# Output projection started further ahead of the group norm, Silu of the gate moved behind the final-state store, and more filler matmuls before the expert gather

A Trainium2 kernel in raw Bass, reviewed for correctness before it was run.

## The reference

~~~python
import math
import jax, jax.numpy as jnp
from jax import lax
import numpy as np
D_MODEL = 1024
BATCH = 1
SEQ = 256
DEPTH = 2
DEC_BATCH = 8
DEC_SEQ = 1
PAST_LEN = 2048
PAGE_SIZE = 128
N_EVEN = (DEPTH + 1) // 2
N_ODD = DEPTH // 2
SSD_HEAD_DIM = 64
SSD_HEADS = 16
D_SSD = SSD_HEADS * SSD_HEAD_DIM
SSD_GROUPS = 4
SSD_HEADS_PER_GROUP = SSD_HEADS // SSD_GROUPS
SSD_STATE = 128
SSD_CONV = 4
SSD_CHUNK = 128
SSD_CONV_DIM = D_SSD + 2 * SSD_GROUPS * SSD_STATE
DT_MIN = 0.001
DT_MAX = 0.1
GMLP_CHUNK = 128
GMLP_GROUPS = 8
D_GMLP = D_MODEL
GMLP_GROUP_DIM = D_GMLP // GMLP_GROUPS
IN_DIM = D_SSD + SSD_CONV_DIM + SSD_HEADS + 2 * D_GMLP
MIX_DIM = D_SSD + D_GMLP
D_CONF = D_MODEL
CONF_KERNEL = 31
D_FF = 2816
N_EXPERTS = 8
TOP_K = 2
RMS_EPS = 1e-6
LN_EPS = 1e-5
kernel_name = "hybrid_ssd_gmlp_conformer_moe_step"
def rmsnorm(x, g):
    xf = x.astype(jnp.float32)
    y = xf * lax.rsqrt(jnp.mean(xf * xf, axis=-1, keepdims=True) + RMS_EPS)
    return (y * g.astype(jnp.float32)).astype(x.dtype)
def layernorm(x, g, b):
    xf = x.astype(jnp.float32)
    mu = jnp.mean(xf, axis=-1, keepdims=True)
    var = jnp.mean(jnp.square(xf - mu), axis=-1, keepdims=True)
    y = (xf - mu) * lax.rsqrt(var + LN_EPS) * g.astype(jnp.float32) + b.astype(jnp.float32)
    return y.astype(x.dtype)
def pad_len(a, new_len):
    return jnp.pad(a, [(0, 0), (0, new_len - a.shape[1])] + [(0, 0)] * (a.ndim - 2))
def causal_dwconv(x, buf, w, b):
    xp = jnp.concatenate([buf.astype(x.dtype), x], axis=1)
    y = lax.conv_general_dilated(xp, w[:, None, :].astype(x.dtype), window_strides=(1,), padding='VALID',
                                 dimension_numbers=('NWC', 'WIO', 'NWC'), feature_group_count=x.shape[-1])
    return y + b.astype(x.dtype), xp[:, xp.shape[1] - (w.shape[0] - 1):]
def segsum(a):
    t = a.shape[-1]
    cs = jnp.cumsum(a, axis=-1)
    seg = cs[..., :, None] - cs[..., None, :]
    return jnp.where(jnp.tril(jnp.ones((t, t), dtype=bool)), seg, -jnp.inf)
def ssd_chunked(xdt, a_dt, bm, cm, init_state):
    bsz, L = xdt.shape[:2]
    t = min(L, SSD_CHUNK)
    nc = -(-L // t)
    lp = nc * t
    xc = pad_len(xdt, lp).reshape(bsz, nc, t, SSD_GROUPS, SSD_HEADS_PER_GROUP, SSD_HEAD_DIM)
    ac = pad_len(a_dt, lp).reshape(bsz, nc, t, SSD_GROUPS, SSD_HEADS_PER_GROUP).transpose(0, 3, 4, 1, 2)
    bc = pad_len(bm, lp).reshape(bsz, nc, t, SSD_GROUPS, SSD_STATE)
    cc = pad_len(cm, lp).reshape(bsz, nc, t, SSD_GROUPS, SSD_STATE)
    a_cs = jnp.cumsum(ac, axis=-1)
    decay_in = jnp.exp(segsum(ac))
    cb = jnp.einsum('bclgn,bcsgn->bcgls', cc, bc)
    y_diag = jnp.einsum('bcgls,bgrcls,bcsgrp->bclgrp', cb, decay_in, xc)
    decay_to_end = jnp.exp(a_cs[..., -1:] - a_cs)
    chunk_states = jnp.einsum('bclgn,bgrcl,bclgrp->bcgrpn', bc, decay_to_end, xc)
    chunk_states = jnp.concatenate([init_state[:, None], chunk_states], axis=1)
    a_last = jnp.pad(a_cs[..., -1], [(0, 0), (0, 0), (0, 0), (1, 0)])
    decay_chunk = jnp.exp(segsum(a_last))
    states = jnp.einsum('bgrzc,bcgrpn->bzgrpn', decay_chunk, chunk_states)
    prev_states, final_state = states[:, :-1], states[:, -1]
    y_off = jnp.einsum('bclgn,bcgrpn,bgrcl->bclgrp', cc, prev_states, jnp.exp(a_cs))
    y = (y_diag + y_off).reshape(bsz, lp, SSD_GROUPS, SSD_HEADS_PER_GROUP, SSD_HEAD_DIM)[:, :L]
    return y, final_state
def gated_group_rmsnorm(y, z, g):
    bsz, L, _ = y.shape
    yf = y.astype(jnp.float32) * jax.nn.silu(z.astype(jnp.float32))
    yg = yf.reshape(bsz, L, SSD_GROUPS, D_SSD // SSD_GROUPS)
    yg = yg * lax.rsqrt(jnp.mean(yg * yg, axis=-1, keepdims=True) + RMS_EPS)
    return (yg.reshape(bsz, L, D_SSD) * g.astype(jnp.float32)).astype(z.dtype)
def chunk_gmlp(u, v, ln_g, ln_b, w_s, b_s):
    u = jax.nn.gelu(u)
    v = layernorm(jax.nn.gelu(v), ln_g, ln_b)
    bsz, L, _ = v.shape
    t = min(L, GMLP_CHUNK)
    nc = -(-L // t)
    lp = nc * t
    vp = pad_len(v, lp).reshape(bsz, nc, t, GMLP_GROUPS, GMLP_GROUP_DIM)
    ws = jnp.where(jnp.tril(jnp.ones((t, t), dtype=bool)), w_s[:, :t, :t], 0.0).astype(v.dtype)
    mixed = jnp.einsum('gij,bcjgd->bcigd', ws, vp) + b_s[:, :t].T.astype(v.dtype)[None, None, :, :, None]
    mixed = mixed.reshape(bsz, lp, D_GMLP)[:, :L]
    return u * mixed, v
def swiglu(h, wg, wu, wd):
    return (jax.nn.silu(h @ wg) * (h @ wu)) @ wd
def moe_swiglu(h, router, wg, wu, wd):
    logits = (h @ router).astype(jnp.float32)
    top_v, top_i = lax.top_k(logits, TOP_K)
    gates = jax.nn.softmax(top_v, axis=-1)
    out = jnp.zeros_like(h)
    for e in range(N_EXPERTS):
        gate_e = jnp.sum(jnp.where(top_i == e, gates, 0.0), axis=-1)[..., None].astype(h.dtype)
        out = out + gate_e * swiglu(h, wg[e], wu[e], wd[e])
    return out
def even_mixer(h, ssm_state, conv_buf, p, i):
    bsz, L, _ = h.shape
    f32 = jnp.float32
    proj = h @ p['w_in_even'][i]
    s1 = D_SSD
    s2 = s1 + SSD_CONV_DIM
    s3 = s2 + SSD_HEADS
    s4 = s3 + D_GMLP
    z, xbc, dt_raw, u, v = jnp.split(proj, [s1, s2, s3, s4], axis=-1)
    xbc, new_buf = causal_dwconv(xbc, conv_buf, p['ssd_conv_w'][i], p['ssd_conv_b'][i])
    xbc = jax.nn.silu(xbc)
    xs, bm, cm = jnp.split(xbc, [D_SSD, D_SSD + SSD_GROUPS * SSD_STATE], axis=-1)
    xs = xs.astype(f32).reshape(bsz, L, SSD_GROUPS, SSD_HEADS_PER_GROUP, SSD_HEAD_DIM)
    bm = bm.astype(f32).reshape(bsz, L, SSD_GROUPS, SSD_STATE)
    cm = cm.astype(f32).reshape(bsz, L, SSD_GROUPS, SSD_STATE)
    dt = jax.nn.softplus(dt_raw.astype(f32) + p['ssd_dt_bias'][i].astype(f32))
    dt = dt.reshape(bsz, L, SSD_GROUPS, SSD_HEADS_PER_GROUP)
    a = -jnp.exp(p['ssd_a_log'][i].astype(f32)).reshape(SSD_GROUPS, SSD_HEADS_PER_GROUP)
    init = ssm_state.astype(f32).reshape(bsz, SSD_GROUPS, SSD_HEADS_PER_GROUP, SSD_HEAD_DIM, SSD_STATE)
    y, final = ssd_chunked(xs * dt[..., None], dt * a, bm, cm, init)
    d_skip = p['ssd_d'][i].astype(f32).reshape(SSD_GROUPS, SSD_HEADS_PER_GROUP)[:, :, None]
    y = (y + d_skip * xs).reshape(bsz, L, D_SSD)
    y = gated_group_rmsnorm(y, z, p['ssd_norm'][i])
    g_out, v_rows = chunk_gmlp(u, v, p['gmlp_ln_g'][i], p['gmlp_ln_b'][i], p['gmlp_w_s'][i], p['gmlp_b_s'][i])
    mix = jnp.concatenate([y, g_out], axis=-1) @ p['w_out_even'][i]
    new_state = final.reshape(bsz, SSD_HEADS, SSD_HEAD_DIM, SSD_STATE).astype(ssm_state.dtype)
    return mix, new_state, new_buf.astype(conv_buf.dtype), v_rows
def conformer_conv(h, conv_buf, p, i):
    a = h @ p['conf_w1'][i] + p['conf_b1'][i]
    val, gate = jnp.split(a, 2, axis=-1)
    a = val * jax.nn.sigmoid(gate)
    c, new_buf = causal_dwconv(a, conv_buf, p['conf_dw_w'][i], p['conf_dw_b'][i])
    c = jax.nn.silu(layernorm(c, p['conf_ln_g'][i], p['conf_ln_b'][i]))
    return c @ p['conf_w2'][i] + p['conf_b2'][i], new_buf.astype(conv_buf.dtype)
def trunk(x, ssm_states, ssd_bufs, conf_bufs, p):
    new_ssm, new_ssd_buf, new_conf_buf, v_rows = [], [], [], []
    for layer in range(DEPTH):
        i = layer // 2
        if layer % 2 == 0:
            mix, s, cb, vr = even_mixer(rmsnorm(x, p['norm_mix_even'][i]), ssm_states[i], ssd_bufs[i], p, i)
            new_ssm.append(s)
            new_ssd_buf.append(cb)
            v_rows.append(vr)
            x = x + mix
            x = x + swiglu(rmsnorm(x, p['norm_ffn_even'][i]), p['ffn_w_gate'][i], p['ffn_w_up'][i], p['ffn_w_down'][i])
        else:
            mix, cb = conformer_conv(rmsnorm(x, p['norm_mix_odd'][i]), conf_bufs[i], p, i)
            new_conf_buf.append(cb)
            x = x + mix
            x = x + moe_swiglu(rmsnorm(x, p['norm_ffn_odd'][i]), p['moe_router'][i], p['moe_w_gate'][i],
                               p['moe_w_up'][i], p['moe_w_down'][i])
    y = rmsnorm(x, p['final_norm'])
    return y, jnp.stack(new_ssm), jnp.stack(new_ssd_buf), jnp.stack(new_conf_buf), jnp.stack(v_rows)
def setup_inputs(seed: int = 0) -> dict:
    key = jax.random.key(seed)
    ks = iter(jax.random.split(key, 48))
    def nrm(shape, scale):
        return scale * jax.random.normal(next(ks), shape, jnp.float32)
    def gain(shape):
        return 1.0 + nrm(shape, 0.05)
    dt0 = jnp.exp(jax.random.uniform(next(ks), (N_EVEN, SSD_HEADS), jnp.float32,
                                     minval=math.log(DT_MIN), maxval=math.log(DT_MAX)))
    dt_bias = dt0 + jnp.log(-jnp.expm1(-dt0))
    a_log = jnp.log(jax.random.uniform(next(ks), (N_EVEN, SSD_HEADS), jnp.float32, minval=1.0, maxval=16.0))
    return {
        'x_prompt': nrm((BATCH, SEQ, D_MODEL), 1.0),
        'x_sample': nrm((DEC_BATCH, DEC_SEQ, D_MODEL), 1.0),
        'state_ssm': nrm((N_EVEN, DEC_BATCH, SSD_HEADS, SSD_HEAD_DIM, SSD_STATE), 0.1),
        'state_ssd_conv': nrm((N_EVEN, DEC_BATCH, SSD_CONV - 1, SSD_CONV_DIM), 1.0),
        'state_conf_conv': nrm((N_ODD, DEC_BATCH, CONF_KERNEL - 1, D_CONF), 0.5),
        'norm_mix_even': gain((N_EVEN, D_MODEL)),
        'w_in_even': nrm((N_EVEN, D_MODEL, IN_DIM), D_MODEL ** -0.5),
        'ssd_conv_w': nrm((N_EVEN, SSD_CONV, SSD_CONV_DIM), SSD_CONV ** -0.5),
        'ssd_conv_b': nrm((N_EVEN, SSD_CONV_DIM), 0.02),
        'ssd_dt_bias': dt_bias,
        'ssd_a_log': a_log,
        'ssd_d': gain((N_EVEN, SSD_HEADS)),
        'ssd_norm': gain((N_EVEN, D_SSD)),
        'gmlp_ln_g': gain((N_EVEN, D_GMLP)),
        'gmlp_ln_b': nrm((N_EVEN, D_GMLP), 0.02),
        'gmlp_w_s': nrm((N_EVEN, GMLP_GROUPS, GMLP_CHUNK, GMLP_CHUNK), GMLP_CHUNK ** -0.5),
        'gmlp_b_s': 1.0 + nrm((N_EVEN, GMLP_GROUPS, GMLP_CHUNK), 0.1),
        'w_out_even': nrm((N_EVEN, MIX_DIM, D_MODEL), MIX_DIM ** -0.5),
        'norm_ffn_even': gain((N_EVEN, D_MODEL)),
        'ffn_w_gate': nrm((N_EVEN, D_MODEL, D_FF), D_MODEL ** -0.5),
        'ffn_w_up': nrm((N_EVEN, D_MODEL, D_FF), D_MODEL ** -0.5),
        'ffn_w_down': nrm((N_EVEN, D_FF, D_MODEL), D_FF ** -0.5),
        'norm_mix_odd': gain((N_ODD, D_MODEL)),
        'conf_w1': nrm((N_ODD, D_MODEL, 2 * D_CONF), D_MODEL ** -0.5),
        'conf_b1': nrm((N_ODD, 2 * D_CONF), 0.02),
        'conf_dw_w': nrm((N_ODD, CONF_KERNEL, D_CONF), CONF_KERNEL ** -0.5),
        'conf_dw_b': nrm((N_ODD, D_CONF), 0.02),
        'conf_ln_g': gain((N_ODD, D_CONF)),
        'conf_ln_b': nrm((N_ODD, D_CONF), 0.02),
        'conf_w2': nrm((N_ODD, D_CONF, D_MODEL), D_CONF ** -0.5),
        'conf_b2': nrm((N_ODD, D_MODEL), 0.02),
        'norm_ffn_odd': gain((N_ODD, D_MODEL)),
        'moe_router': nrm((N_ODD, D_MODEL, N_EXPERTS), D_MODEL ** -0.5),
        'moe_w_gate': nrm((N_ODD, N_EXPERTS, D_MODEL, D_FF), D_MODEL ** -0.5),
        'moe_w_up': nrm((N_ODD, N_EXPERTS, D_MODEL, D_FF), D_MODEL ** -0.5),
        'moe_w_down': nrm((N_ODD, N_EXPERTS, D_FF, D_MODEL), D_FF ** -0.5),
        'final_norm': gain((D_MODEL,)),
    }
def reference(x_prompt, x_sample, state_ssm, state_ssd_conv, state_conf_conv,
              norm_mix_even, w_in_even, ssd_conv_w, ssd_conv_b, ssd_dt_bias, ssd_a_log, ssd_d, ssd_norm,
              gmlp_ln_g, gmlp_ln_b, gmlp_w_s, gmlp_b_s, w_out_even,
              norm_ffn_even, ffn_w_gate, ffn_w_up, ffn_w_down,
              norm_mix_odd, conf_w1, conf_b1, conf_dw_w, conf_dw_b, conf_ln_g, conf_ln_b, conf_w2, conf_b2,
              norm_ffn_odd, moe_router, moe_w_gate, moe_w_up, moe_w_down, final_norm):
    p = dict(norm_mix_even=norm_mix_even, w_in_even=w_in_even, ssd_conv_w=ssd_conv_w, ssd_conv_b=ssd_conv_b,
             ssd_dt_bias=ssd_dt_bias, ssd_a_log=ssd_a_log, ssd_d=ssd_d, ssd_norm=ssd_norm,
             gmlp_ln_g=gmlp_ln_g, gmlp_ln_b=gmlp_ln_b, gmlp_w_s=gmlp_w_s, gmlp_b_s=gmlp_b_s,
             w_out_even=w_out_even, norm_ffn_even=norm_ffn_even, ffn_w_gate=ffn_w_gate, ffn_w_up=ffn_w_up,
             ffn_w_down=ffn_w_down, norm_mix_odd=norm_mix_odd, conf_w1=conf_w1, conf_b1=conf_b1,
             conf_dw_w=conf_dw_w, conf_dw_b=conf_dw_b, conf_ln_g=conf_ln_g, conf_ln_b=conf_ln_b,
             conf_w2=conf_w2, conf_b2=conf_b2, norm_ffn_odd=norm_ffn_odd, moe_router=moe_router,
             moe_w_gate=moe_w_gate, moe_w_up=moe_w_up, moe_w_down=moe_w_down, final_norm=final_norm)
    bp = x_prompt.shape[0]
    ssm0 = jnp.zeros((N_EVEN, bp) + state_ssm.shape[2:], state_ssm.dtype)
    ssd_buf0 = jnp.zeros((N_EVEN, bp) + state_ssd_conv.shape[2:], state_ssd_conv.dtype)
    conf_buf0 = jnp.zeros((N_ODD, bp) + state_conf_conv.shape[2:], state_conf_conv.dtype)
    y_prompt, ssm_p, ssd_conv_p, conf_conv_p, _v_prompt = trunk(x_prompt, ssm0, ssd_buf0, conf_buf0, p)
    y_sample, ssm_s, ssd_conv_s, conf_conv_s, gmlp_v_s = trunk(x_sample, state_ssm, state_ssd_conv,
                                                               state_conf_conv, p)
    return (y_prompt, y_sample, ssm_p, ssd_conv_p, conf_conv_p, ssm_s, ssd_conv_s, conf_conv_s, gmlp_v_s)
_drawn_inputs = setup_inputs
def setup_inputs(seed=0):
    import zlib
    import numpy as np
    out = dict(_drawn_inputs(seed))
    spreads = {}
    factors = {'gmlp_ln_b': 2.799, 'conf_ln_b': 3.323}
    for name, (base, spread) in spreads.items():
        noise = np.random.default_rng([zlib.crc32(name.encode()), seed]).standard_normal(out[name].shape)
        drawn = base * np.exp(spread * noise) if base else spread * noise
        out[name] = __import__('jax').numpy.asarray(drawn.astype(out[name].dtype))
    for name, factor in factors.items():
        out[name] = (out[name] * factor).astype(out[name].dtype)
    return out
~~~

## The kernel before

This version passed the check below.

Parts that the change does not touch are left out, as marked.

~~~python
from contextlib import ExitStack
import concourse.bass as bass
from concourse import mybir
F32 = mybir.dt.float32
I32 = mybir.dt.int32
ALU = mybir.AluOpType
ACT = mybir.ActivationFunctionType
AX = mybir.AxisListType
P = 128
D = 1024
DC = D // P
TP = 256
TS = 8
T = TP + TS
BLK = 3
ROWS = (P, P, TS)
XBC = 16
HEADS = 16
HD = 64
GR = 4
NST = 128
FF = 2816
FC = FF // P
EXP = 8
FIRST_EXPERT = 0
SEQ_RANK = (0, 2, 4, 3, 5, 1, 6, 7)
SEQ_CAP = (64, 96, 64, 96, 64, 128, 64, 64)
STATIC = 7
XROUNDS = 4
SCAT = DC // 2
PIECES = 24
RING_PIECES = 12
RING_COLS = 33792
UPS = DC
DOWNS = 2 * DC
SEGS = ((0, 3), (3, 6), (6, 9), (9, 11))
WIDE = [P * (b1 - b0) for b0, b1 in SEGS]
HALF = 11 * P
CUT = 510
GATE_BANKS = {64: (0, 1, 2, 3), 96: (6, 7, 0, 1, 2, 3), P: (0, 1, 2, 6, 7, 3)}
UP_BANKS = {64: (6, 7, 0, 1), 96: (6, 7, 0, 1, 2, 3), P: (0, 1, 2, 6, 7, 3)}
FULLS = {cap: len(banks) - 1 for cap, banks in GATE_BANKS.items()}
HTK = (0, 2, 4, 1, 3, 5)
# ... lines 44 to 59 left out
EXITS = {cap: exits(cap) for cap in (64, 96, P)}
# ... lines 61 to 66 left out
TURNS = {cap: turns(cap) for cap in (64, 96, P)}
TURNS_FIRST = {64: 2, 96: 3, P: 6}
TURNS_OF_DOWN = {64: (1, 2, 3, 4), 96: (3, 4, 5, 6), P: (5, 5, 6, 8)}
# ... lines 70 to 85 left out
COLS, STARTS, LAST_OVER, PIECE_SLOT = piece_table()
EARLY = (7, 0, 1, 6, 8, 2, 3, 4, 5, 9, 10, 11)
EARLY_WAIT = {7: ("cg", 7), 1: ("taps", 4), 6: ("taps", 6), 8: ("taps", 7), 2: ("w2", 3), 4: ("w2", 7), 10: ("ht", 5)}
SLOT_SEMS = ("w_slot0", "mw1", "w_slot1", "w_small0", "w_slot2", "w_small1", "mw6", "w_slot3", "mw8", "w_small2", "mw10",
             "mw11")
KC = 31
PE_CHUNKS = (4, 5, 6, 7)
DVE_CHUNKS = (0, 1, 2, 3)
TAPS_BETWEEN = 15
MEANS_AFTER = ((), (0, 4), (1, 5), (6, 7, 2, 3))
TG = 8
CB = 32
REPL = TP + 4 * (TG - 1)
ITEMS = 1 + EXP * XROUNDS
LOADS = FF // 256
RMS_EPS = 1e-6
LN_EPS = 1e-5
NEG_BIG = -1e30
PARAMS = (("norm_mix_even", 8), ("ssd_conv_b", 16), ("ssd_norm", 8), ("gmlp_ln_g", 8), ("gmlp_ln_b", 8),
          ("norm_ffn_even", 8), ("norm_mix_odd", 8), ("conf_b1", 16), ("conf_dw_b", 8), ("conf_ln_g", 8),
          ("conf_ln_b", 8), ("conf_b2", 8), ("norm_ffn_odd", 8))
COL = {}
for _name, _n in PARAMS:
    COL[_name] = sum(n for _, n in PARAMS[:len(COL)])
PROWS = sum(n for _, n in PARAMS)
COL["ssd_conv_w"] = 128
COL["conf_dw_w"] = 256
def psum_tiles():
# ... lines 114 to 152 left out
    for i in range(9):
        if i < 8:
            add(("z", i), ("z_raw", i + 1))
            add(("cb", i), ("m_ready", i + 1))
            add(("cr", i), *((("seg_ready", 4 * i + 4),) + ((("ecs_ready", i - 3),) if i >= 4 else ())))
# ... lines 158 to 211 left out
USES = bank_uses()
STEP4 = USES[EXP]["start"][0] - USES[EXP - 1]["start"][0]
STEP5 = USES[EXP]["start"][1] - USES[EXP - 1]["start"][1]
EXIT_BASE = [sum(len(EXITS[SEQ_CAP[k]]) for k in range(s)) for s in range(EXP)]
TURN_BASE = [sum(len(TURNS[SEQ_CAP[k]]) for k in range(s)) for s in range(EXP)]
FULL_BASE = [sum(FULLS[SEQ_CAP[k]] for k in range(s)) for s in range(EXP)]
XEXITS, XTURNS, XFULLS = len(EXITS[SEQ_CAP[STATIC]]), len(TURNS[SEQ_CAP[STATIC]]), FULLS[SEQ_CAP[STATIC]]
def build(nc, i, o):
    TILES = psum_tiles()
    NUM = {name: n for n, (name, _) in enumerate(TILES)}
    RING = 7
    ctx = ExitStack()
    with ctx:
        def sb(name, cols, dt=F32, parts=P):
            return ctx.enter_context(nc.sbuf_tensor(name, [parts, cols], dt))
        sems = {}
        def sem(name):
            if name not in sems:
                sems[name] = ctx.enter_context(nc.semaphore(name))
# ... lines 231 to 244 left out
        XT = XTt[:, :].rearrange("p (c t) -> p c t", c=DC)
        H = Ht[:, :].rearrange("p (c t) -> p c t", c=DC)
# ... lines 247 to 265 left out
        GV = reg(8496, DC * T).rearrange("p (c t) -> p c t", c=DC)
# ... lines 267 to 284 left out
        Z = mix[:, 0:DC, :]
        U = mix[:, DC:XBC, :]
# ... lines 287 to 311 left out
        bcd = nc.dram_tensor("sample_rows", [TS, 1024], F32).ap()
        BCS = [BCr[:, :, 0:512], BCr[:, :, 512:1024], scr(0, 1024).rearrange("p (s n) -> p s n", s=2),
               big[:, 24576:25600].rearrange("p (s n) -> p s n", s=2)]
        BC_OF = (0, 1, 3, 2, 0, 1, 0, 3)
        BC_FREE = {4: 1, 5: 2, 6: 5, 7: 3}
        BC_ALL = [16 * BC_OF.count(n) for n in range(4)]
        BC_COUNT = [16 * (BC_OF[:k].count(BC_OF[k]) + 1) for k in range(TS)]
        HT = reg(0, FC * T).rearrange("p (f t) -> p f t", f=FC)
        NPE = len(PE_CHUNKS)
# ... lines 321 to 331 left out
        CC = reg(CA0 + 8240, DC * T).rearrange("p (c t) -> p c t", c=DC)
# ... lines 333 to 338 left out
        spread = [nc.dram_tensor(f"spread{n}", [P, REPL + 3], F32).ap() for n in range(NPE)]
# ... lines 340 to 345 left out
        hT32 = hTt[:, HALF:HALF + 2 * WIDE[0]].rearrange("p (y b h r j) -> p y b h r j", y=2, h=2, r=2, j=32)
        accT = reg(8704, DC * T).rearrange("p (c t) -> p c t", c=DC)
        yout = both[:, 0:BLK * D].rearrange("p (k d) -> p k d", k=BLK)
        ysb = reg(11776, 1024)
# ... lines 350 to 354 left out
        L = rt[:, 0:24]
# ... lines 356 to 371 left out
        NT = EXP + EXP * XROUNDS + 2
# ... lines 373 to 389 left out
        LAST_BANK = ((1, 3), (0, 2), (7, 5))
# ... lines 391 to 398 left out
        hrows = nc.dram_tensor("hrows", [T, D], F32).ap()
        psum = [ctx.enter_context(nc.psum_tensor(f"ps{b}", [P, 512], F32)) for b in range(8)]
        STAT = psum[7]
# ... lines 402 to 410 left out
        NSM = len(small_steps)
        NBIG = len(big_steps)
        LAST_TILE = [("xbc", 4 * k + 3) for k in range(4)] + [(x, 4 * k + 3) for x in "vuz" for k in range(2)]
# ... lines 414 to 417 left out
        DMAS = {"in": 1, "out": 1, "ffn": 2, "down": 1, "conf1": 2, "conf2": 1}
        STEP = {}
# ... lines 420 to 425 left out
        REP_SEMS = [(f"w_small{n}", arrived[f"w_small{n}"]) for n in range(3)] + [(f"copied{n}", BC_ALL[n]) for n in (2, 3)]
        for n in range(3):
            arrived[f"w_small{n}"] += 64
        PIECE_SEMS = [(name, arrived.get(name, 0)) for name in SLOT_SEMS]
# ... lines 430 to 697 left out
        def _(act):
# ... lines 699 to 703 left out
            def square(k, c, SQ):
                if k == 0:
                    act.wait_ge(sem("xT_ready"), 6)
                else:
                    act.wait_ge(sem("res_ready"), 8 * (k - 1) + c + 1)
                a.activation(SQ[:, c, :], (accT if k == 3 else XT)[:, c, :], ACT.Square).then_inc(sem("sq_ready"), 1)
            def load_root_table():
                a.activation(eps[:, 2:3], eps[:, 0:1], ACT.Sqrt)
# ... lines 712 to 728 left out
            for c in range(XBC + 2):
# ... lines 730 to 735 left out
                if c >= 2:
                    act.wait_ge(sem("conv_ready"), c - 1)
                    a.activation(xc[:, c - 2, 0:TP], xc[:, c - 2, 0:TP], ACT.Silu).then_inc(sem("xc_ready"), 1)
            act.wait_ge(sem("convs_ready"), 1)
            a.activation(xc[:, :, TP:T], xc[:, :, TP:T], ACT.Silu).then_inc(sem("xc_ready"), 1)
            act.wait_ge(sem("dt_raw"), 2)
            a.activation(dtm, dtx, ACT.Abs).then_inc(sem("dt_act"), 1)
# ... lines 743 to 760 left out
                if k >= 4:
                    act.wait_ge(sem("sy_mul"), BC_FREE[k])
                act.dma_start(BCS[BC_OF[k]], bcd[k:k + 1, :].rearrange("a (s n) -> a s n", s=2).broadcast_to(
                    [P, 2, 512])).then_inc(sem(f"copied{BC_OF[k]}"), 16)
            for c in range(DC):
                filled(act, ("v", c))
                a.activation(GV[:, c, :], tile(("v", c))[:, 0:T], ACT.Gelu_apprx_tanh).then_inc(sem("gv_ready"), 1)
                if c == 2:
                    for k in range(4):
                        sample_bc(k)
                if c == 1:
                    for k in range(2):
                        filled(act, ("sBC", k))
                        a.activation(sBC[:, 512 * k:512 * (k + 1)], tile(("sBC", k))[0:TS, :], ACT.Copy).then_inc(
                            sem("sbc_ready"), 1)
                    act.wait_ge(sem("sbc_ready"), 2)
                    act.dma_start(bcd, sBC).then_inc(sem("bcd_stored"), 16)
            for k in range(DC):
                filled(act, ("u", k))
                a.activation(U[:, k, :], tile(("u", k))[:, 0:T], ACT.Gelu_apprx_tanh).then_inc(sem("u_ready"), 1)
                if k in (1, 4):
                    part = ("lnv_mean_part", "lnv_var_part")[k // 4]
                    act.wait_ge(sem("stat_full"), STATS.index(part) + 1)
                    a.activation(SQ1[:, 0, :], STAT[:, 0:T], ACT.Copy, scale=1.0 / 32).then_inc(sem("stat_read"), 1)
                if k in (1, 2, 6, 7):
                    sample_bc((1, 2, 6, 7).index(k) + 4)
                if k == 3:
                    for c in range(DC):
                        act.wait_ge(sem("gv_cent"), c + 1)
                        a.activation(SQ1[:, c, :], GV[:, c, :], ACT.Square).then_inc(sem("vsq_ready"), 1)
                if k == 4:
                    load_root_table()
                    root("lnv_var", 1)
            act.wait_ge(sem("tot_ready"), 2)
            a.activation(wend, wend, ACT.Exp).then_inc(sem("wend_ready"), 1)
            a.activation(wfin, wfin, ACT.Exp).then_inc(sem("wend_ready"), 1)
            for q in range(2):
                filled(act, ("Btok", q))
                a.activation(Btok[:, q, :], tile(("Btok", q))[:, :], ACT.Copy).then_inc(sem("btok_ready"), 1)
            for k in range(2):
                filled(act, ("vrow", k))
                a.activation(vrows[:, 512 * k:512 * (k + 1)], tile(("vrow", k))[0:TS, :], ACT.Copy).then_inc(
                    sem("vrow_ready"), 1)
            act.wait_ge(sem("vrow_ready"), 2)
            act.dma_start(o["gmlp_v"][0].rearrange("b s d -> (b s) d"), vrows).then_inc(sem("side_stored"), 16)
            for k in range(4):
                filled(act, ("vtok", k))
                a.activation(vtok[:, k // 2, 512 * (k % 2):512 * (k % 2) + 512], tile(("vtok", k))[:, :],
                             ACT.Copy).then_inc(sem("vtok_ready"), 1)
            for k in range(2):
                filled(act, ("prevT", k))
                a.activation(prevT[:, 512 * k:512 * (k + 1)], tile(("prevT", k))[:, :], ACT.Copy).then_inc(
                    sem("prevT_ready"), 1)
            for k in range(8):
                filled(act, ("z", k))
                a.activation(Z[:, k, :], tile(("z", k))[:, 0:T], ACT.Copy).then_inc(sem("z_raw"), 1)
                act.wait_ge(sem("seg_ready"), 4 * k + 4)
                a.activation(dec[:, k % 2], dec[:, k % 2], ACT.Exp).then_inc(sem("dec_ready"), 1)
                if k >= 4:
                    if k >= 6:
                        act.wait_ge(sem("cs_scaled"), k - 5)
                    a.activation(ecs[:, k % 2], tile(("cr", k))[:, :].rearrange("p (r l) -> p r l", r=4),
                                 ACT.Exp).then_inc(sem("ecs_ready"), 1)
            act.wait_ge(sem("z_raw"), 8)
            a.activation(Z, Z, ACT.Silu).then_inc(sem("z_raw"), 1)
            for k in range(2):
                filled(act, ("fst", k))
                a.activation(fsto[:, 512 * k:512 * (k + 1)], tile(("fst", k))[:, :], ACT.Copy).then_inc(
                    sem("fst_ready"), 1)
            act.wait_ge(sem("fst_ready"), 2)
            act.dma_start(o["ssm_prompt"][0, 0].rearrange("(c r) p n -> (r p) c n", r=2),
                          fsto.rearrange("p (c n) -> p c n", c=DC)).then_inc(sem("side_stored"), 16)
            load_root_table()
            for c in range(DC):
                act.wait_ge(sem("gated"), c + 1)
                a.activation(SQ1[:, c, :], Z[:, c, :], ACT.Square).then_inc(sem("gsq_ready"), 1)
            for g in range(GR):
                filled(act, ("gn", g))
                if g >= 2:
                    act.wait_ge(sem("yn_ready"), 2 * g - 2)
                a.activation((rstd, muS)[g % 2][:, :], tile(("gn", g))[:, 0:T], ACT.Sqrt, scale=1.0 / 256,
                             bias=eps[:, 0:1]).then_inc(sem("gn_read"), 1)
            for c in range(DC):
                square(1, c, SQ2)
            root("norm1", 0)
            crd = i["state_conf_conv"][0].rearrange("(s b) k d -> (b k) s d", s=2)
            for b in range(4):
                act.wait_ge(sem(f"st_stored{b}"), 32)
            act.dma_start(ccr[0:120], crd).then_inc(sem("ccr_loaded"), 16)
            for f in range(FC):
                act.wait_ge(sem("fg_scaled"), f + 1)
                a.activation(siluG[:, f % 2, :], siluG[:, f % 2, :], ACT.Silu).then_inc(sem("fg_ready"), 1)
            for k in range(4):
                filled(act, ("cbT", k))
                a.activation(ccb[:, 480 * k:480 * (k + 1)], tile(("cbT", k))[:, 0:480], ACT.Copy).then_inc(
                    sem("ccb_ready"), 1)
            load_root_table()
            for c in range(DC):
                square(2, c, SQ2)
            root("norm2", 0)
            def replicate(n):
                c = PE_CHUNKS[n]
                act.wait_ge(sem("ca_ready"), c + 1)
                if n >= 2:
                    act.wait_ge(sem(REP_SEMS[n - 2][0]), REP_SEMS[n - 2][1] + 64)
                act.dma_start(spread[n], ca[:, c, 0:REPL + 3]).then_inc(sem(f"copied{n % 2}"), 16)
            for c in range(DC):
                bcol = COL["conf_b1"] + 8 + c
                if c:
                    filled(act, ("cg", c))
                    gate_in = tile(("cg", c))[:, 0:T]
                else:
                    act.wait_ge(sem("fg_scaled"), FC + 1)
                    gate_in = sgb[:, 0, :]
                if c >= 2:
                    act.wait_ge(sem("ca_ready"), c - 1)
                a.activation(sgb[:, c % 2, :], gate_in, ACT.Sigmoid, bias=par[:, bcol:bcol + 1]).then_inc(
                    sem("sg_ready"), 1)
                if c - 1 in PE_CHUNKS:
                    replicate(PE_CHUNKS.index(c - 1))
            replicate(NPE - 1)
            for n, c in enumerate(PE_CHUNKS):
                filled(act, ("taps", c))
                b = COL["conf_dw_b"] + c
                a.activation(CC[:, c, 0:TP], tile(("taps", c))[:, 0:TP], ACT.Identity, bias=par[:, b:b + 1]).then_inc(
                    sem("cc_taps"), 1)
            load_root_table()
            for c in range(DC):
                act.wait_ge(sem("cc_cent"), c + 1)
                a.activation(SQ2[:, c, :], CC[:, c, :], ACT.Square).then_inc(sem("csq_ready"), 1)
            root("lnc_var", 1)
            for c in range(DC):
                act.wait_ge(sem("cc_norm"), c + 1)
                gcol, bcol = COL["conf_ln_g"] + c, COL["conf_ln_b"] + c
                a.activation(CC[:, c, :], CC[:, c, :], ACT.Silu, bias=par[:, bcol:bcol + 1],
                             scale=par[:, gcol:gcol + 1]).then_inc(sem("cc_ready"), 1)
            for k in range(2):
# ... lines 898 to 922 left out
            def moe_item(s, t):
                cap = SEQ_CAP[s]
                used = PIECES * s + t * PIECES
                def silu(bank, p0, p1, r, a0, nb, q0, q1, at):
# ... lines 927 to 930 left out
                    a.activation(act_view(p0, p1, r, a0, nb, q0, q1), exit_view(GATE_BANKS[cap][bank], p0, p1, nb, q0, q1, at),
                                 ACT.Silu).then_inc(sem("moe_silu"), 1)
                def columns(n):
                    bank = TURNS[cap][n][0]
# ... lines 935 to 980 left out
        def _(dve):
# ... lines 982 to 1192 left out
            then(v.tensor_tensor(xsm, xsm, sy, ALU.add))
            dve.wait_ge(sem("z_raw"), 9)
            dve.wait_ge(sem("y_ready"), 16)
            for c in range(DC):
# ... lines 1197 to 1210 left out
            def residual(k, name, bias=None, gain=None):
                for c in range(DC):
# ... lines 1213 to 1221 left out
                    src = tile((name, c))[:, 0:T]
                    sums = accT if k == 2 else XT
                    if bias:
                        ins = v.scalar_tensor_tensor(out=sums[:, c, :], in0=src, scalar=col(bias, c), in1=XT[:, c, :],
# ... lines 1226 to 1447 left out
            def scattered(n4, n5):
                for b in range(SCAT):
                    lo, hi = accT[:, b, :], accT[:, SCAT + b, :]
                    dve.wait_ge(sem("t_full4"), n4 + (b + 1))
                    v.tensor_tensor(lo, lo, psum[4][:, 0:T], ALU.add).then_inc(sem("t_free4"), 1)
# ... lines 1453 to 1520 left out
        def _(pe):
# ... lines 1522 to 1559 left out
            def stat_joined(name, part):
                pe.wait_ge(sem("stat_read"), STATS.index(name))
                mm(STAT[:, 0:T], ones[:, :], part, start=True, stop=True).then_inc(sem("stat_full"), 1)
            def keep_busy(n, src):
                for _ in range(n):
                    mm(STAT[:, 0:T], ident[:, :], src, start=True, stop=True)
# ... lines 1566 to 1684 left out
                ps = claim(("vtok", k))
                for j in range(4):
                    ins = tr(ps[:, P * j:P * (j + 1)], GV[:, 4 * half + j, P * q:P * (q + 1)], ident[:, :])
                done(ins)
            pe.wait_ge(sem("xw_ready"), 1)
            pe.wait_ge(sem("btok_ready"), 2)
            for k in range(2):
                ps = claim(("prevT", k))
                for j in range(2):
                    g = 2 * k + j
                    ins = mm(ps[:, 256 * j:256 * (j + 1)], Btok[:, 0, P * g:P * (g + 1)], xw0[:, 256 * g:256 * (g + 1)],
                             start=True, stop=True)
                done(ins)
            pe.wait_ge(sem("wsT_ready"), 2)
            pe.wait_ge(sem("vtok_ready"), 4)
            for g in range(DC):
                ps = claim(("mx", g))
                for q in range(2):
                    ins = mm(ps[:, P * q:P * (q + 1)], vtok[:, q, P * g:P * (g + 1)], wsT[:, P * g:P * (g + 1)],
                             start=True, stop=True)
                done(ins)
            def last_states():
                pe.wait_ge(sem("xf_ready"), 2)
                for k in range(2):
                    ps = claim(("fst", k))
                    for j in range(4):
                        c = 4 * k + j
                        for q in range(2):
                            ins = mm(ps[:, P * j:P * (j + 1)], xf[:, q, P * c:P * (c + 1)],
                                     Btok[:, q, P * (c // 2):P * (c // 2 + 1)], start=q == 0, stop=q == 1)
                    done(ins)
            for k in range(9):
                if k < 8:
                    q, g = k // 4, k % 4
                    w = weights(("in", 512 * (k // 4))).rearrange("p (c n) -> p c n", c=DC)
                    project(("z", k), w, P * (k % 4), DC, H)
                    ps = claim(("cb", k))
                    done(mm(ps[:, 0:P], xc[:, 8 + g, P * q:P * (q + 1)], xc[:, 12 + g, P * q:P * (q + 1)], start=True,
                            stop=True))
                    ps = claim(("cr", k))
                    for r in range(4):
                        h = 16 * q + 4 * g + r
                        ins = mm(ps[:, P * r:P * (r + 1)], adt[:, h:h + 1].broadcast_to([P, P]), upper[:, :],
                                 start=True, stop=True)
                    done(ins)
                if k >= 1:
                    q, g = (k - 1) // 4, (k - 1) % 4
                    s = (k - 1) % 2
                    if k == 8:
                        last_states()
                    ps = claim(("y", k - 1))
                    pe.wait_ge(sem("m_ready"), k)
                    if q == 1:
                        pe.wait_ge(sem("prevT_ready"), 2)
                        pe.wait_ge(sem("cs_scaled"), g + 1)
                    for r in range(4):
                        h = 4 * g + r
                        dst = ps[HD * (r % 2):HD * (r % 2) + HD, P * (r // 2):P * (r // 2 + 1)]
                        ins = mm(dst, xdt[:, q, HD * h:HD * (h + 1)], Mt[:, s, r, :], start=True, stop=q == 0)
                        if q == 1:
                            ins = mm(dst, prevT[:, HD * h:HD * (h + 1)], Cs[:, s, r, :], start=False, stop=True)
                    done(ins)
            pe.wait_ge(sem("gout_ready"), 16)
            AHEAD = 3
            for n in range(AHEAD):
                w = weights(("out", 256 * (n // 2))).rearrange("p (c n) -> p c n", c=XBC)
                at = NUM[("wo", n)]
                for sname, value in TILES[at - RING][1]:
                    pe.wait_ge(sem(sname), value)
                for c in range(DC, XBC):
                    mm(psum[at % RING][:, 0:T], w[:, c, P * (n % 2):P * (n % 2) + P], mix[:, c, :], start=c == DC,
                       stop=False)
            for g in range(GR):
                ps = claim(("gn", g))
                pe.wait_ge(sem("gated"), DC + g + 1)
                done(mm(ps[:, 0:T], ones[:, :], SQ1[:, 2 * g, :], start=True, stop=True))
            out_w = [weights(("out", 256 * (n // 2))).rearrange("p (c n) -> p c n", c=XBC) for n in range(AHEAD)]
            ahead = [claim(("wo", n)) for n in range(AHEAD)]
            for g in range(GR):
                pe.wait_ge(sem("yn_ready"), 2 * g + 2)
                for n in range(AHEAD):
                    for c in (2 * g, 2 * g + 1):
                        ins = mm(ahead[n][:, 0:T], out_w[n][:, c, P * (n % 2):P * (n % 2) + P], mix[:, c, :],
                                 start=False, stop=c == DC - 1)
                    if g == GR - 1:
                        done(ins)
            for n in range(AHEAD, DC):
                w = weights(("out", 256 * (n // 2))).rearrange("p (c n) -> p c n", c=XBC)
                ps = claim(("wo", n))
                for c in list(range(DC, XBC)) + list(range(DC)):
                    ins = mm(ps[:, 0:T], w[:, c, P * (n % 2):P * (n % 2) + P], mix[:, c, :], start=c == DC,
                             stop=c == DC - 1)
                done(ins)
            for s in range(LOADS):
                w = weights(("ffn", s))
                for j in range(2):
                    for m, name in enumerate(("fg", "fu")):
                        project((name, 2 * s + j), w[:, 2048 * m:2048 * (m + 1)].rearrange("p (c n) -> p c n", c=DC),
                                P * j, DC, H, ("h_ready", DC) if s + j + m == 0 else None)
                        if s + j + m == 0:
                            stat_two(1)
            pe.wait_ge(sem("par_ready"), 3)
            ps = claim("wp")
            for j in range(4):
                for d in range(4):
                    taps_d = par[:, 256:512].rearrange("p (g d c) -> p g d c", g=TG, d=4)[:, :, d, DC - NPE:DC]
                    ins = mm(ps[CB * d:CB * (d + 1), TG * NPE * j:TG * NPE * (j + 1)], ident[:, CB * j:CB * (j + 1)],
                             taps_d, start=True, stop=True)
            done(ins)
            pe.wait_ge(sem("ccr_loaded"), 16)
            for k in range(4):
                ps = claim(("cbT", k))
                for j in range(4):
                    c, half = 2 * k + j // 2, j % 2
                    ins = tr(ps[:, 120 * j:120 * (j + 1)], ccr[0:120, half, P * c:P * (c + 1)], ident[0:120, 0:120])
                done(ins)
            pe.wait_ge(sem("fh_ready"), FC)
            for s in range(4):
                w = weights(("down", s))[:, 0:FC * 256].rearrange("p (c n) -> p c n", c=FC)
                for j in range(2):
                    project(("fd", 2 * s + j), w, P * j, FC, HT)
            for s in range(4):
                w = weights(("conf1", s))
                for j in range(2):
                    for m, name in enumerate(("cv", "cg")):
                        fresh = {(0, 0): ("h_ready", 2 * DC), (1, 0): ("h_ready", 3 * DC)}.get((2 * s + j, m))
                        project((name, 2 * s + j), w[:, 2048 * m:2048 * (m + 1)].rearrange("p (c n) -> p c n", c=DC),
# ... lines 1812 to 1814 left out
            MEAN_ORDER = sum(MEANS_AFTER, ())
# ... lines 1816 to 1838 left out
            for k in range(2):
                ps = claim(("crw", k))
                for j in range(4):
                    ins = tr(ps[0:38, P * j:P * (j + 1)], ca[:, 4 * k + j, TP:TP + 38], ident[:, :])
                done(ins)
            for c in range(DC):
                stat("lnc_var", "csq_ready", 0, SQ2, c)
            pe.wait_ge(sem("stat_read"), STATS.index("lnc_var") + 1)
            keep_busy(6, XT[:, 0, :])
            wr = wrt[:, :].rearrange("p (c n) -> p c n", c=DC)
            lg = tile("lg")
            def logits(c):
                if c == 0:
                    for sname, value in TILES[NUM["lg"] - RING][1]:
                        pe.wait_ge(sem(sname), value)
                    pe.wait_ge(sem("router_loaded"), 16)
                    pe.wait_ge(sem("moe_zero"), 2)
                    mm(lg[:, 0:24], ident[:, :], L, start=True, stop=False)
                pe.wait_ge(sem("h_ready"), 4 * DC + c + 1)
                for k in (0, 1, 2) if c < DC - 1 else (1, 2, 0):
                    n = ROWS[k]
                    ins = mm(lg[0:n, 8 * k:8 * k + 8], H[:, c, P * k:P * k + n], wr[:, c, :], start=False,
                             stop=k == 0 and c == DC - 1)
                return ins
            for s in range(2):
                w = weights(("conf2", s))[:, 0:4096].rearrange("p (c n) -> p c n", c=DC)
                for j in range(4):
                    project(("w2", 4 * s + j), w, P * j, DC, CC, ("cc_ready", 0) if s + j == 0 else None)
                    for c in range(3) if 4 * s + j == 3 else range(4 * s + j - 1, 4 * s + j) if 4 * s + j > 3 else ():
                        logits(c)
            def turn_rows(name, m, k, src):
                ps = claim((name, m))
                n = ROWS[k // 2]
                for j in range(4):
                    c = 4 * (k % 2) + j
                    ins = tr(ps[0:n, P * j:P * (j + 1)], src[:, c, P * (k // 2):P * (k // 2) + n], ident[:, :])
                done(ins)
            turn_rows("ht", 0, HTK[0], H)
            stat_two(3)
            ins = logits(DC - 1)
            assert claim("lg") is lg
            done(ins)
            for m in range(1, 3):
                turn_rows("ht", m, HTK[m], H)
            pe.wait_ge(sem("stat_read"), len(STATS))
            ps = claim("rtok")
            for k in range(BLK):
                n = ROWS[k]
                ins = mm(ps[0:n, k:k + 1], rstd[0:1, P * k:P * k + n], ones[0:1, 0:1], start=True, stop=True)
            done(ins)
            keep_busy(1, accT[:, 0, :])
            for m in range(3, 6):
                turn_rows("ht", m, HTK[m], H)
            pe.wait_ge(sem("mask_ready"), 1)
            ps = claim("pos")
            for k in range(BLK):
                mm(ps[:, 8 * k:8 * k + 8], supper[:, :], mask[:, 8 * k:8 * k + 8], start=True, stop=k == 0)
                for b in range(k):
                    mm(ps[:, 8 * k:8 * k + 8], ones[:, :], mask[:, 8 * b:8 * b + 8], start=False, stop=b == k - 1)
            for b in range(BLK):
                ins = mm(ps[:, 24:32], ones[:, :], mask[:, 8 * b:8 * b + 8], start=b == 0, stop=b == BLK - 1)
            done(ins)
            assert turn[0] == len(TILES)
            keep_busy(1, accT[:, 0, :])
            def gather(cap, value):
                pe.wait_ge(sem("sel_ready"), value)
                for b in range(BLK):
                    for half in range(2):
                        ins = mm(STAT[64 * half:64 * half + cap, :], Sel[:, b, 0:cap],
                                 htok[:, b, 512 * half:512 * (half + 1)], start=b == 0, stop=b == BLK - 1)
                ins.then_inc(sem("first_full"), 1)
            def turn_first(cap):
                for half in range(2):
                    pe.wait_ge(sem(("first_lo", "first_hi")[half]), 1)
                    rows = slice(64 * half, 64 * half + cap)
                    for c in range(4):
                        ins = tr(psum[4 + half][:, cap * c:cap * (c + 1)], first[rows, P * c:P * (c + 1)],
                                 ident[rows, rows])
                    ins.then_inc(sem(f"t_full{4 + half}"), 1)
            def turn_rows_in(cap, value, n4, n5, looped):
                pe.wait_ge(sem("rows_loaded"), value)
                for half, n in enumerate((n4, n5)):
                    pe.wait_ge(sem(f"t_free{4 + half}"), n)
                    for c in range(4):
                        d = 4 * half + c
                        out, rows = psum[4 + half][:, cap * c:cap * (c + 1)], xrow[0:cap, P * d:P * (d + 1)]
                        if looped:
                            ins = mm(out, rows, ident[0:cap, 0:cap], start=True, stop=True)
                        else:
                            ins = tr(out, rows, ident[0:cap, 0:cap])
                    ins.then_inc(sem(f"t_full{4 + half}"), 1)
            def turn_gates(value, n4, n5=None, rows=None):
                pe.wait_ge(sem("t_free4"), n4)
                if rows is None or rows[1]:
                    pe.wait_ge(sem("selg_ready"), value)
                    for b in range(BLK):
                        ins = tr(psum[4][:, P * b:P * (b + 1)], SelG[:, b, :], ident[:, :])
                if rows:
                    cap, _, chosen = rows
                    pe.wait_ge(sem("sel_ready"), chosen)
                    for b in range(BLK):
                        ins = mm(psum[4][0:cap, BLK * P:BLK * P + 1], Sel[:, b, 0:cap], tokid[:, b:b + 1],
                                 start=b == 0, stop=b == BLK - 1)
                ins.then_inc(sem("t_full4"), 1)
                if n5 is not None:
                    pe.wait_ge(sem("t_free5"), n5)
                    for b in range(BLK):
                        ins = tr(psum[5][:, P * b:P * (b + 1)], SelX[:, b, :], ident[:, :])
                    ins.then_inc(sem("t_full5"), 1)
            def scatter(cap, value, selT, n4, n5, blocks):
                if 0 in blocks:
                    pe.wait_ge(sem("ysb_lo"), value)
                    pe.wait_ge(sem("ysb_hi"), value)
                    pe.wait_ge(sem("t_free4"), selT + 1)
                for b in blocks:
                    at = slice(P * b, P * b + P)
                    if cap == 96:
                        pe.wait_ge(sem("t_free4"), n4 + b)
                        pe.wait_ge(sem("t_free5"), n5 + b)
                        for m, turned in enumerate((SelGT, SelXT)):
                            for h in range(2):
                                rows = slice(64 * h, 64 * h + 64)
                                ins = mm(psum[4 + h][:, 0:T], ysb[rows, 512 * m + P * b:512 * m + P * b + P],
                                         turned[rows, 0:T], start=m == 0, stop=m == 1)
                                if m:
                                    ins.then_inc(sem(f"t_full{4 + h}"), 1)
                        continue
# ... lines 1966 to 1974 left out
            def sum_rows(k, h):
                n = ROWS[k]
                for j in range(4):
                    mm(psum[LAST_BANK[k][h]][0:n, P * j:P * (j + 1)], accT[:, 4 * h + j, P * k:P * k + n], ident[:, :],
                       start=j == 0, stop=False)
            def mark_sums(opened):
# ... lines 1981 to 2149 left out
STATS = ("norm0", "lnv_mean_part", "lnv_mean", "lnv_var_part", "lnv_var", "norm1", "norm2", "lnc_mean", "lnc_var", "norm3")
_INS = ['x_prompt', 'x_sample', 'state_ssm', 'state_ssd_conv', 'state_conf_conv', 'norm_mix_even', 'w_in_even',
# ... lines 2152 to 2155 left out
_OUTS = [("y_prompt", (1, TP, D)), ("y_sample", (TS, 1, D)), ("ssm_prompt", (1, 1, HEADS, HD, NST)),
# ... lines 2157 to 2159 left out
def kernel(**inputs):
# ... lines 2161 to 2166 left out
    for name in _INS:
        a = _np.ascontiguousarray(inputs[name])
        arrays[f"in_{name}_dram"] = a
        ins[name] = nc.dram_tensor(f"in_{name}_dram", a.shape, _mybir.dt.from_np(a.dtype), kind="ExternalInput").ap()
    for name, shape in _OUTS:
        outs[name] = nc.dram_tensor(f"out_{name}_dram", shape, _mybir.dt.float32, kind="ExternalOutput").ap()
# ... lines 2173 to 2176 left out
~~~

## The change

The change aims to keep the tensor engine busy around the gated group norm of the even mixer. It opens four output-projection tiles on the gMLP half of `mix`, instead of three, before the norm's statistics are needed, and adds the SSD half group by group as it is normalised. ScalarE now copies out and stores the prompt's final state before it runs the wide Silu over `Z`, so that the banks of `fst` come free sooner. Two more filler matmuls before the first expert gather keep the array's clock up while the routing is computed.

~~~diff
--- before.py
+++ after.py
@@ -820,17 +820,17 @@
                     if k >= 6:
                         act.wait_ge(sem("cs_scaled"), k - 5)
                     a.activation(ecs[:, k % 2], tile(("cr", k))[:, :].rearrange("p (r l) -> p r l", r=4),
                                  ACT.Exp).then_inc(sem("ecs_ready"), 1)
-            act.wait_ge(sem("z_raw"), 8)
-            a.activation(Z, Z, ACT.Silu).then_inc(sem("z_raw"), 1)
             for k in range(2):
                 filled(act, ("fst", k))
                 a.activation(fsto[:, 512 * k:512 * (k + 1)], tile(("fst", k))[:, :], ACT.Copy).then_inc(
                     sem("fst_ready"), 1)
             act.wait_ge(sem("fst_ready"), 2)
             act.dma_start(o["ssm_prompt"][0, 0].rearrange("(c r) p n -> (r p) c n", r=2),
                           fsto.rearrange("p (c n) -> p c n", c=DC)).then_inc(sem("side_stored"), 16)
+            act.wait_ge(sem("z_raw"), 8)
+            a.activation(Z, Z, ACT.Silu).then_inc(sem("z_raw"), 1)
             load_root_table()
             for c in range(DC):
                 act.wait_ge(sem("gated"), c + 1)
                 a.activation(SQ1[:, c, :], Z[:, c, :], ACT.Square).then_inc(sem("gsq_ready"), 1)
@@ -1744,9 +1744,9 @@
                         if q == 1:
                             ins = mm(dst, prevT[:, HD * h:HD * (h + 1)], Cs[:, s, r, :], start=False, stop=True)
                     done(ins)
             pe.wait_ge(sem("gout_ready"), 16)
-            AHEAD = 3
+            AHEAD = 4
             for n in range(AHEAD):
                 w = weights(("out", 256 * (n // 2))).rearrange("p (c n) -> p c n", c=XBC)
                 at = NUM[("wo", n)]
                 for sname, value in TILES[at - RING][1]:
@@ -1898,9 +1898,9 @@
             for b in range(BLK):
                 ins = mm(ps[:, 24:32], ones[:, :], mask[:, 8 * b:8 * b + 8], start=b == 0, stop=b == BLK - 1)
             done(ins)
             assert turn[0] == len(TILES)
-            keep_busy(1, accT[:, 0, :])
+            keep_busy(3, accT[:, 0, :])
             def gather(cap, value):
                 pe.wait_ge(sem("sel_ready"), value)
                 for b in range(BLK):
                     for half in range(2):
~~~

## The check

The check is the build for the chip, then a run in the instruction-level simulator with its race detector on. The run must end, and the outputs must be finite and agree with the reference within bounds. The ways it can end:

A. it passes
B. a data race: two accesses to the same memory (SBUF, PSUM or DRAM) that nothing orders, a PSUM bank conflict among them
C. a semaphore race: a wait that different increments can meet, or an increment or clear that is not ordered with a wait and can change what the wait sees
D. deadlock or hang: instructions wait on each other for ever, whether the build finds the cycle, the simulator stops, or the run times out
E. NaN or inf turns up in an output or on the way
F. wrong values: finite, but they differ from the reference by more than the check allows
G. a read of memory that was never written or still holds another tile's data, or an access out of bounds
H. the build refuses the kernel: no space, an operand or instruction that the hardware rules do not allow, or a check of the builder such as low-precision accumulation
I. the chip stops the program with an error

## The review, before the run

**PSUM ring at the output projection (highest risk).** Tiles take banks in list order, `psum[at % RING]` with `RING = 7`. A tile may be written once the releases of the tile seven places earlier are met, `TILES[at - RING][1]`. The claims visible on PE give the order here: z6, cb6, cr6, y5, z7, cb7, cr7, y6, fst0, fst1, y7, gn0 to gn3, wo0, wo1 and so on. Numbering z6 as 0 gives fst0 = 8, fst1 = 9, y7 = 10, gn0 = 11, gn3 = 14, wo0 = 15.

The ahead loop runs before any `gn` matmul is issued, and its waits resolve as follows.
- wo0 (15) needs 8, fst0, which ScalarE frees with `fst_ready`.
- wo1 (16) needs 9, fst1, freed the same way.
- wo2 (17) needs 10, y7, which is evacuated without any `gn` tile.
- wo3 (18) needs 11, which is gn0.

gn0 is read by ScalarE's Sqrt, which does `.then_inc(sem("gn_read"), 1)` after `filled(act, ("gn", g))`. The `add` line for `gn` is not shown, but any valid release must follow that read. PE would therefore wait for the read of gn0 inside `for sname, value in TILES[at - RING][1]`. The matmul that fills gn0 stands later in the same PE program, after `ps = claim(("gn", g))`.

PE waits for ScalarE, and ScalarE waits for a fill that PE has not reached. No other engine fills gn0 in the visible code, which has no other increment of `gn_read` either. Four `gn` tiles plus three tiles ahead is exactly seven banks; a fourth does not fit. The tile list is outside the change, and the claims still come in the order gn then wo, so nothing moves wo3 to another bank.

If the release were somehow already met, wo3's open group would share a bank with gn0. gn0's `start=True` would then clear the written-bits under it, as the Trainium skill's page "PSUM — Partial Sum Buffer" describes, and the partial sum would be lost. The wait should stop the run before that.

**Silu moved behind `fst`.** Silu still waits for `z_raw` 8, and VectorE still waits for `z_raw` 9. The `fst` copies need PE's `last_states`, which needs `xf_ready` 2.

VectorE must evacuate y7 before its gated loop, and PE fills y7 after `last_states`. `xf` therefore has to be produced before VectorE waits for the Silu, and there is no cycle. fst0 and fst1 need cb6 and cr6 released; neither depends on the Silu. gn0 needs z7's `z_raw` 8, which is also independent.

**Semaphore totals.** `z_raw` still ends at 9, `fst_ready` at 2, and `side_stored` gains the same 16 from the same queue. The last two ScalarE stores keep their order. Safe.

**Weights for the fourth tile.** n = 2 and n = 3 both use `("out", 256)`, which three tiles ahead already needed. No new piece of the weight ring is required.

**Accumulation flags.** The ahead matmuls start at `c == DC` with `stop=False`. The later ones use `start=False` and end at `c == DC - 1`. The final loop starts at `AHEAD`, so no column is missed or doubled.

**`keep_busy(3, accT[:, 0, :])`.** It writes only `STAT`, after PE has waited for `stat_read` at `len(STATS)`, and reads the same operand as the single matmul before. `gather` later opens `STAT` with `start=True` on the same in-order engine. VectorE's later writes to `accT` follow `t_full4`, which PE raises afterwards. Safe.

**Layouts and numerics.** Shapes and dtypes are unchanged, and the order of the sum for wo3 matches the old one (gMLP half first).

The place that deserves the least trust is the wait for wo3 in the ahead loop.

Chances: A 3%, B 2%, C 0.5%, D 92%, E 0.3%, F 1%, G 0.5%, H 0.5%, I 0.2%.

Forecast: D

## The result

The version deadlocked.

~~~text
DeadlockException: Deadlock detected!
simulate(): machine quiescent with 63 timeline(s) still parked — deadlock:
  core 0 I-105: parked on SemWait { wait: SyncWait { sync_type: semaphore, id: 158, ant_name: Some("psum_full"), wait_mode: sem_ge_imm, wait_value: Some(116), wait_reg: None }, receive_overhead_ns: 0 }
  core 0 I-1101: parked on SemWait { wait: SyncWait { sync_type: semaphore, id: 158, ant_name: Some("psum_full"), wait_mode: sem_ge_imm, wait_value: Some(111), wait_reg: None }, receive_overhead_ns: 8 }
  core 0 I-1103: parked on DeviceAcquire { device: Engine { engine: Activation, component: WAIT_STAGE }, role: OTHER, parts: DeviceParts { mask: 65535, mode: 0 } }
  core 0 I-1105: parked on DeviceAcquire { device: Engine { engine: Activation, component: WAIT_STAGE }, role: OTHER, parts: DeviceParts { mask: 65535, mode: 0 } }
  core 0 I-2128: parked on SemWait { wait: SyncWait { sync_type: semaphore, id: 127, ant_name: Some("gn_read"), wait_mode: sem_ge_imm, wait_value: Some(1), wait_reg: None }, receive_overhead_ns: 7 }
  core 0 I-2130: parked on DeviceAcquire { device: Engine { engine: DVE, component: WAIT_STAGE }, role: OTHER, parts: DeviceParts { mask: 65535, mode: 0 } }
  core 0 I-2131: parked on DeviceAcquire { device: Engine { engine: DVE, component: WAIT_STAGE }, role: OTHER, parts: DeviceParts { mask: 65535, mode: 0 } }
  core 0 I-2133: parked on DeviceAcquire { device: Engine { engine: DVE, component: WAIT_STAGE }, role: OTHER, parts: DeviceParts { mask: 65535, mode: 0 } }
  core 0 I-2135: parked on DeviceAcquire { device: Engine { engine: DVE, component: WAIT_STAGE }, role: OTHER, parts: DeviceParts { mask: 65535, mode: 0 } }
  core 0 I-2136: parked on DeviceAcquire { device: Engine { engine: DVE, component: WAIT_STAGE }, role: OTHER, parts: DeviceParts { mask: 65535, mode: 0 } }
  core 0 I-2138: parked on DeviceAcquire { device: Engine { engine: DVE, component: WAIT_STAGE }, role: OTHER, parts: DeviceParts { mask: 65535, mode: 0 } }
  core 0 I-2140: parked on DeviceAcquire { device: Engine { engine: DVE, component: WAIT_STAGE }, role: OTHER, parts: DeviceParts { mask: 65535, mode: 0 } }
  core 0 I-2141: parked on DeviceAcquire { device: Engine { engine: DVE, component: WAIT_STAGE }, role: OTHER, parts: DeviceParts { mask: 65535, mode: 0 } }
  core 0 I-2148: parked on DeviceAcquire { device: Engine { engine: DVE, component: ISSUE_QUEUE }, role: OTHER, parts: DeviceParts { mask: 65535, mode: 0 } }
  core 0 I-4325: parked on DeviceAcquire { device: Engine { engine: PE
~~~

## The repair

A later version passed the same check. Against the failing version:

~~~diff
--- before.py
+++ after.py
@@ -1739,31 +1739,34 @@
                         pe.wait_ge(sem("cs_scaled"), g + 1)
                     for r in range(4):
                         h = 4 * g + r
                         dst = ps[HD * (r % 2):HD * (r % 2) + HD, P * (r // 2):P * (r // 2 + 1)]
                         ins = mm(dst, xdt[:, q, HD * h:HD * (h + 1)], Mt[:, s, r, :], start=True, stop=q == 0)
                         if q == 1:
                             ins = mm(dst, prevT[:, HD * h:HD * (h + 1)], Cs[:, s, r, :], start=False, stop=True)
                     done(ins)
             pe.wait_ge(sem("gout_ready"), 16)
-            AHEAD = 4
+            AHEAD = 3
+            def group_sums():
+                for g in range(GR):
+                    ps = claim(("gn", g))
+                    pe.wait_ge(sem("gated"), DC + g + 1)
+                    done(mm(ps[:, 0:T], ones[:, :], SQ1[:, 2 * g, :], start=True, stop=True))
             for n in range(AHEAD):
                 w = weights(("out", 256 * (n // 2))).rearrange("p (c n) -> p c n", c=XBC)
                 at = NUM[("wo", n)]
                 for sname, value in TILES[at - RING][1]:
                     pe.wait_ge(sem(sname), value)
                 for c in range(DC, XBC):
                     mm(psum[at % RING][:, 0:T], w[:, c, P * (n % 2):P * (n % 2) + P], mix[:, c, :], start=c == DC,
                        stop=False)
-            for g in range(GR):
-                ps = claim(("gn", g))
-                pe.wait_ge(sem("gated"), DC + g + 1)
-                done(mm(ps[:, 0:T], ones[:, :], SQ1[:, 2 * g, :], start=True, stop=True))
+                if n == AHEAD - 2:
+                    group_sums()
             out_w = [weights(("out", 256 * (n // 2))).rearrange("p (c n) -> p c n", c=XBC) for n in range(AHEAD)]
             ahead = [claim(("wo", n)) for n in range(AHEAD)]
             for g in range(GR):
                 pe.wait_ge(sem("yn_ready"), 2 * g + 2)
                 for n in range(AHEAD):
                     for c in (2 * g, 2 * g + 1):
                         ins = mm(ahead[n][:, 0:T], out_w[n][:, c, P * (n % 2):P * (n % 2) + P], mix[:, c, :],
                                  start=False, stop=c == DC - 1)
                     if g == GR - 1:
~~~

## Which parts matter

Each of these was run through the same check:

- only the part of the repair at lines 1748 to 1748 (from `AHEAD = 4`) of the failing version: passed the check

## Why

The line at fault is `AHEAD = 4`. The tiles of the ring take banks in list order (`psum[at % RING]`, `RING = 7`). The ahead loop waits by hand for the release of the tile seven places earlier, `TILES[at - RING][1]`, before it writes.

PE claims gn0, gn1, gn2 and gn3, and then wo0, wo1, wo2 and wo3, with nothing between them. wo3 is therefore seven places after gn0 and takes gn0's bank. wo0, wo1 and wo2 fall on the banks of fst0, fst1 and y7, which come free without any `gn` tile.

**Code order.** On PE, the wait for wo3 stands in the loop `for n in range(AHEAD)`. The matmul that fills gn0 stands after that loop, in `for g in range(GR)` under `ps = claim(("gn", g))`. On ScalarE, `filled(act, ("gn", g))` stands before the Sqrt that ends in `.then_inc(sem("gn_read"), 1)`.

**Who waits for whom.** PE waits at wo3 for gn0 to be read. ScalarE cannot read gn0 before PE fills it, and that fill is later in PE's own program. VectorE waits for the Sqrt's result.

**The message agrees.**
- I-2128 waits for `gn_read` at 1, and the VectorE instructions listed after it are stuck behind it. So no group Sqrt has run.
- I-1101 waits for `psum_full` at 111, and the ScalarE instructions after it are stuck. VectorE's wait for `z_raw` at 9 stands before its gated loop, so ScalarE is past the wide Silu, and past the `fst` copies in front of it. ScalarE's next PSUM wait in code order is the one for gn0.
- I-105 waits for `psum_full` at 116. If 111 is gn0's fill and each tile adds one, 112 to 114 are the other `gn` tiles, 115 is wo0 and 116 is wo1. All of these are behind the same point in PE's program.

On the same count, gn0 is tile number 110 and wo3 is 117, and both give 5 modulo 7.

**The repair.** The part of the repair at this line, which restores `AHEAD = 3`, was run alone and passed, so that line is the cure. With three tiles ahead, the last wait is for y7, and four `gn` tiles plus three `wo` tiles fill the seven banks exactly. The cycle is removed, not hidden.

The other repair lines, which call `group_sums` at `n == AHEAD - 2` in place of the later loop, only issue the group sums before the third tile ahead. They are not needed for the check. The passing run kept the moved Silu and `keep_busy(3, accT[:, 0, :])`, so neither fails the check without `AHEAD = 4`, and the cycle above does not pass through them.

**Not settled.** The printed message breaks off at PE's first entry, so PE's own semaphore wait is not shown. The `add` line with gn0's release, the body of `filled`, and VectorE's gated loop and its wait for `gn_read` are left out. Any release that follows the read of gn0 gives the same cycle. I-105's engine is not printed.

## On a chip

The same program would hang on a chip. PE's stream would wait on a semaphore whose increment depends on a later instruction of that same stream, and the Trainium skill's page "Debugging Trainium Hangs" names unsatisfiable semaphore waits as a cause of kernel hangs. This rests on the code and that page; no chip run is shown.

## The review in hindsight

The review was right. The deciding step was to number the claims from z6 = 0, which put gn0 at 11 and wo3 at 18, exactly `RING` apart. It then saw that the fill of gn0 "stands later in the same PE program". It also handled the missing `add` line well, arguing that any valid release must follow the read of gn0.

Its clearance of the moved Silu leaned on VectorE lines that are not printed ("VectorE must evacuate y7 before its gated loop"). The run with only `AHEAD = 3` restored kept that move and passed, so the conclusion held.

The review placed the stop at PE's wait for wo3. The truncated message does not print that wait. It does show the two consequences: ScalarE parked on `psum_full` and VectorE parked on `gn_read` at 1.

## What to carry to other kernels

When a change opens more tiles ahead in a ring of PSUM banks, number the tiles and find which earlier tile holds the bank of each one opened. If such a holder is filled later in the same engine's program than the wait for its release, the wait can never be met. Count the tiles opened early plus the tiles that must pass between them: here three and four fit seven banks, and four and four do not.
